# A change to a kernel

A Trainium2 kernel in raw Bass. Each change is traced through the code before it is run; then its result is given, and at the end why.

## The inputs

From the reference program:

~~~python
D_MODEL = 1024
BATCH = 1
SEQ = 512
DEPTH = 2
N_MIXERS = 2
N_POOL_LAYERS = (DEPTH + 1) // 2
N_MLA_LAYERS = DEPTH // 2
POOL_WINDOWS = (2, 4, 8, 16)
N_POOL_GROUPS = len(POOL_WINDOWS)
POOL_GROUP = D_MODEL // N_POOL_GROUPS
N_HEADS = D_MODEL // 128
QK_NOPE_DIM = 128
QK_ROPE_DIM = 64
V_HEAD_DIM = 128
Q_LORA_RANK = 3 * D_MODEL // 8
KV_LORA_RANK = D_MODEL // 8
QK_HEAD_DIM = QK_NOPE_DIM + QK_ROPE_DIM
ROPE_THETA = 10000.0
Q_BLOCK = 128
D_FF = ((8 * D_MODEL // 3 + 255) // 256) * 256
RMS_EPS = 1e-6
DEPTH_2 = 1
N_MIXERS_2 = 4
QBLOCK = 128
NORM_EPS = 1e-6
NEG_BIG = -1e30
F32 = jnp.float32
DA_HEADS = 8
DA_HEAD_DIM = 64
DA_IN_WIDTH = 3 * DA_HEADS * 2 * DA_HEAD_DIM
NSA_HEADS = 16
NSA_KV_GROUPS = 2
NSA_HEAD_DIM = 64
NSA_QBLOCK = 64
CMP_BLOCK = 32
CMP_STRIDE = 16
CMP_HIDDEN = 256
SEL_BLOCK = 64
N_SELECT = 8
WINDOW = 512
NSA_IN_WIDTH = NSA_HEADS * NSA_HEAD_DIM + 6 * NSA_KV_GROUPS * NSA_HEAD_DIM + 3 * NSA_HEADS
GDN_HEADS = 8
GDN_HEAD_DIM = 128
def setup_inputs(seed=0):
    out = dict(first_inputs(seed))
    for name, value in second_inputs(seed + 1).items():
        if name != "x":
            out[name + "_2"] = value
    return out
def setup_inputs(seed=0):
    import zlib
    import numpy as np
    out = dict(_drawn_inputs(seed))
    spreads = {}
    factors = {'mla_q_norm': 8.0,
     'mla_kv_norm': 6.359,
     'norm_ffn_2': 3.616,
     'da_q_norm_2': 3.797,
     'da_k_norm_2': 3.41,
     'da_subln_2': 3.66,
     'moe_b_group_2': 4.746,
     'moe_b_router_2': 7.007}
    for name, (base, spread) in spreads.items():
        noise = np.random.default_rng([zlib.crc32(name.encode()), seed]).standard_normal(out[name].shape)
        drawn = base * np.exp(spread * noise) if base else spread * noise
        out[name] = jnp.asarray(drawn.astype(out[name].dtype))
    for name, factor in factors.items():
        out[name] = (out[name] * factor).astype(out[name].dtype)
    return out
~~~

## The kernel

This version passes the check below. Parts that the changes do not touch are left out, as marked.

~~~python
from contextlib import ExitStack
from dataclasses import dataclass
import numpy as np
import concourse.bass as bass
from concourse import mybir
F32 = mybir.dt.float32
F32R = mybir.dt.float32r
I32 = mybir.dt.int32
U32 = mybir.dt.uint32
ALU = mybir.AluOpType
ACT = mybir.ActivationFunctionType
AX_X = mybir.AxisListType.X
P = 128
S = 512
T = S // P
D = 1024
C = D // P
# ... lines 18 to 20 left out
UNIT = 2048
SLOTS = 2
# ... lines 23 to 34 left out
E = 16
# ... lines 36 to 118 left out
        rest = np.where(inside, 1.0 / win, 0.0) - (s == t)
        s = np.arange(16)[None, :]
        prev = np.where(s + P - win < t, 1.0 / win, 0.0)
        band[:, g * P:(g + 1) * P] = first
        band[:, (4 + g) * P:(5 + g) * P] = rest
        band[:, 8 * P + 16 * g:8 * P + 16 * (g + 1)] = prev
    return out, band
def build_program(nc, stream, experts, x, positions, gains, rows, lams, router, consts, band, out, moe_rows):
    ctx = ExitStack()
    with ctx:
        def sb(name, shape, dt=F32, where=None):
            return (where or ctx).enter_context(nc.sbuf_tensor(name, shape, dt))
        stage_sems = []
        def lasting(name):
            return nc.alloc_semaphore(name)
        def sem(name):
            stage_sems.append(nc.alloc_semaphore(name))
            return stage_sems[-1]
        def recycle():
            nc.clear_and_free_semaphores(list(stage_sems))
            stage_sems.clear()
            nc.all_engine_barrier()
        PS = ctx.enter_context(nc.psum_tensor("PS", [P, 8, 512], F32))
        X = sb("X", [P, T, D])
        cst = sb("cst", [P, CONST_WIDTH])
        gain = sb("gain", [P, GAIN_WIDTH])
        rstd = sb("rstd", [P, 8])
        spare = sb("spare", [P, 8])
        final_row = sb("final_row", [P, D])
        AH = sb("AH", [P, C, S], F32R)
        AL = sb("AL", [P, C, S], F32R)
        wctx = ctx.enter_context(ExitStack())
        raw = sb("raw", [P, SLOTS, UNIT], where=wctx)
        WH = sb("WH", [P, SLOTS, UNIT], F32R, where=wctx)
        WL = sb("WL", [P, SLOTS, UNIT], F32R, where=wctx)
        def const(name):
            a, w = CONST_COLS[name]
            return cst[:, a:a + w]
        def gain_col(name, c=0):
            a, _ = GAIN_COLS[name]
            return gain[:, a + c:a + c + 1]
        ident = const("ident")
        final_row_here = lasting("final_row_here")
        moe_gain_here = lasting("moe_gain_here")
        unit_landed = [lasting(f"unit_landed{k}") for k in range(SLOTS)]
        unit_hi = lasting("unit_hi")
        unit_lo = lasting("unit_lo")
        unit_used = lasting("unit_used")
        def load_unit(sp, u, turn=0):
            v = u + SLOTS * turn
            if u >= SLOTS:
                sp.wait_ge(unit_lo, v - SLOTS + 1)
            src = stream[u, :, :] if isinstance(turn, int) else stream[bass.ds(v, 1), :, :].rearrange("a p n -> p (a n)")
            sp.dma_start(raw[:, u % SLOTS, :], src).then_inc(unit_landed[u % SLOTS], 16)
        def split_hi(act, u, turn=0):
            act.wait_ge(unit_landed[u % SLOTS], 16 * (u // SLOTS + 1) + 16 * turn)
            if u >= SLOTS:
                act.wait_ge(unit_used, u - SLOTS + 1 + SLOTS * turn)
            act.activation(WH[:, u % SLOTS, :], raw[:, u % SLOTS, :], ACT.Copy).then_inc(unit_hi, 1)
        def split_lo(dve, u, turn=0):
            dve.wait_ge(unit_hi, u + 1 + SLOTS * turn)
            dve.tensor_tensor(WL[:, u % SLOTS, :], raw[:, u % SLOTS, :], WH[:, u % SLOTS, :].bitcast(F32),
                              ALU.subtract).then_inc(unit_lo, 1)
        def product(pe, acc, lhs_hi, lhs_lo, rhs_hi, rhs_lo, start, stop):
# ... lines 183 to 188 stand in the diff
                junk = PS[:, 2 * t:2 * t + 2, :].rearrange("p a n -> p (a n)")
            act.activation(junk, X[:, t, :], ACT.Square, accum_out=rstd[:, t:t + 1]).then_inc(b.summed, 1)
        def mean_tile(dve, b, n, t):
            dve.wait_ge(b.summed, n + 1)
            dve.tensor_scalar(rstd[:, t:t + 1], rstd[:, t:t + 1], 1.0 / D, EPS, ALU.mult, ALU.add).then_inc(b.meaned, 1)
        def root_tile(act, b, n, t):
            act.wait_ge(b.meaned, n + 1)
            act.activation(rstd[:, 4 + t:5 + t], rstd[:, t:t + 1], ACT.Sqrt).then_inc(b.rooted, 1)
        def invert_tile(dve, b, n, t):
            dve.wait_ge(b.rooted, n + 1)
            dve.reciprocal(rstd[:, t:t + 1], rstd[:, 4 + t:5 + t]).then_inc(b.inverted, 1)
            dve.wait_ge(b.inverted, n + 1)
        def gain_tile(dve, b, n, t, rows_g, row):
            invert_tile(dve, b, n, t)
            if n >= 2:
                dve.wait_ge(b.turned, n - 1)
            dve.scalar_tensor_tensor(rows_g[:, n % 2, :], X[:, t, :], rstd[:, t:t + 1], row[:, :], ALU.mult,
                                     ALU.mult).then_inc(b.gained, 1)
        def turn_tile(pe, b, n, t, rows_g):
            pe.wait_ge(b.gained, n + 1)
            for c in range(C):
                mm = pe.transpose(PS[:, 2 * t + c // 4, (c % 4) * P:(c % 4 + 1) * P], rows_g[:, n % 2, c * P:(c + 1) * P],
                                  ident)
            mm.then_inc(b.turned, 1)
        def tile_banks(t):
            return PS[:, 2 * t:2 * t + 2, :].rearrange("p a (b s) -> p (a b) s", s=P)
        def tile_hi(act, b, n, t):
            act.wait_ge(b.turned, n + 1)
            act.activation(AH[:, :, t * P:(t + 1) * P], tile_banks(t), ACT.Copy).then_inc(b.hi, 1)
        def tile_lo(dve, b, n, t):
            dve.wait_ge(b.hi, n + 1)
            dve.tensor_tensor(AL[:, :, t * P:(t + 1) * P], tile_banks(t), AH[:, :, t * P:(t + 1) * P].bitcast(F32),
                              ALU.subtract).then_inc(b.lo, 1)
        def norm_sems(tag):
            return NormSems(*[sem(tag + name) for name in ("added", "summed", "meaned", "rooted", "inverted", "gained",
                                                           "turned", "hi", "lo")])
        def through_latent_attention(held):
            tile_here = [sem(f"x_tile{t}_here") for t in range(T)]
            gains_here = sem("gains_here")
            consts_here = sem("consts_here")
            tables_here = sem("pool_tables_here")
            row_here = sem("pool_row_here")
            ffn_row_here = sem("ffn_row_here")
            copied = sem("constants_copied")
            warmed = sem("warmed")
            scaled = sem("pool_scaled")
            pooled = sem("pooled")
            p_hi = sem("pooled_hi")
            p_lo = sem("pooled_lo")
            w_scaled = sem("pool_w_scaled")
            w_hi = sem("pool_w_hi")
            mixed = sem("pool_mixed")
            b = norm_sems("n0")
            f = norm_sems("n1")
            v = norm_sems("n2")
            down_made = sem("f0_tile_made")
            mix_row_here = sem("mla_mix_row_here")
            mla_row_here = sem("mla_row_here")
            rope_in = sem("rope_in")
            angle = sem("angle")
            ct_lo = sem("mla_ct_lo")
            kr_rotated = sem("mla_kr_rotated")
            emptied = [sem("mla_up_emptied_act"), sem("mla_up_emptied_dve")]
            with nc.Block() as block, ExitStack() as tmp:
# ... lines 253 to 286 left out
                def _(act):
# ... lines 288 to 302 left out
                    for c in range(C):
                        w = slice(c * 256, (c + 1) * 256)
                        act.activation(WH[:, 0, w], raw[:, 0, w], ACT.Copy,
# ... lines 306 to 323 left out
                def _(dve):
# ... lines 325 to 329 left out
                    def pooled_lo(t):
                        dve.wait_ge(p_hi, t + 1)
                        dve.tensor_tensor(AL[:, :, t * P:(t + 1) * P], tile_banks(t),
# ... lines 333 to 339 left out
                    for c in range(C):
# ... lines 341 to 345 left out
                        ins = dve.scalar_tensor_tensor(WL[:, 0, w], raw[:, 0, w], gain_col("mix0", c),
                                                       WH[:, 0, w].bitcast(F32), ALU.mult, ALU.subtract)
                    ins.then_inc(unit_lo, 1)
# ... lines 349 to 383 left out
                def _(pe):
# ... lines 385 to 399 left out
                    pe.wait_ge(unit_lo, 1)
                    pe.wait_ge(consts_here, 16)
                    for t in range(T):
                        pe.wait_ge(p_lo, t + 1)
                        for g in range(4):
                            for k in range(2):
                                c = 2 * g + k
                                w = slice(c * 256, (c + 1) * 256)
                                mm = product(pe, PS[:, 2 * t + g // 2, (g % 2) * 256:(g % 2 + 1) * 256],
                                             AH[:, c, t * P:(t + 1) * P], AL[:, c, t * P:(t + 1) * P],
                                             WH[:, 0, w], WL[:, 0, w], k == 0, k == 1)
# ... lines 411 to 444 left out
        def down_by_tiles(pe, u0, n, lhs_hi, lhs_lo, leave, ready, first):
            def unit_into(d, t):
                u = u0 + d
                for f in range(2):
                    for half in range(2):
                        w = slice(f * D + half * 512, f * D + half * 512 + 512)
                        j = 2 * d + f
                        mm = product(pe, PS[:, 2 * t + half, :], lhs_hi[:, j, t * P:(t + 1) * P],
                                     lhs_lo[:, j, t * P:(t + 1) * P], WH[:, u % SLOTS, w], WL[:, u % SLOTS, w],
                                     j == 0, j == 2 * n - 1)
                return mm
            for d in range(n - 2):
                pe.wait_ge(unit_lo, u0 + d + 1)
# ... lines 458 to 464 left out
            pe.wait_ge(unit_lo, u0 + a + 1)
# ... lines 466 to 468 left out
            pe.wait_ge(unit_lo, u0 + b + 1)
# ... lines 470 to 478 left out
        def swiglu(block, tag, u0, silu, FH, FL, entered, meanwhile, leave):
# ... lines 480 to 504 left out
            def _(pe):
                def pair(part, k, tokens):
                    slot = (u0 + part) % SLOTS
                    for c in range(C):
                        w = slice(c * 256 + k * P, c * 256 + k * P + P)
                        mm = product(pe, PS[:, 2 * part + k, tokens], WH[:, slot, w], WL[:, slot, w],
                                     AH[:, c, tokens], AL[:, c, tokens], c == 0, c == C - 1)
                    return mm
                for half in range(2):
                    tokens = slice(half * 256, half * 256 + 256)
                    pe.wait_ge(entered.lo, 2 * half + 2)
                    for part, name, made in ((0, "gate", gate_made), (1, "up", up_made)):
                        pe.wait_ge(unit_lo, u0 + part + 1)
# ... lines 518 to 523 left out
                with nc.Fori(1, n, engines=(mybir.EngineType.PE,), hint_back_edge=True) as i:
                    for part, made, free in ((0, gate_made, gate_free), (1, up_made, up_free)):
                        pe.wait_ge(unit_lo, u0 + part + 1 + 2 * i)
# ... lines 527 to 618 left out
        def mla_down(block, tmp, v, added_made, row_here, row, rows_g, mla_row, mla_row_here, angle, ang, rot, CTH, CTL,
# ... lines 620 to 651 left out
            def _(pe):
                def part(p, n):
                    t = ORDER[n]
                    u = U_MLA + p
                    pe.wait_ge(unit_lo, u + 1)
                    pe.wait_ge(v.lo, n + 1)
                    a, b = MLA_PARTS[p]
                    for c in range(a, b):
                        for side in range(2):
                            w = slice((c - a) * 576 + side * 288, (c - a) * 576 + side * 288 + 288)
                            mm = product(pe, PS[:, 2 * t + side, 0:288], AH[:, c, t * P:(t + 1) * P],
                                         AL[:, c, t * P:(t + 1) * P], WH[:, u % SLOTS, w], WL[:, u % SLOTS, w], c == 0,
# ... lines 664 to 797 left out
        def mla_up(block, tmp, CTH, CTL, ct_lo, last_turn, rot, krot, kr_rotated, QN, QR, KN, KR, V, emptied):
# ... lines 799 to 810 left out
            def bank(n):
# ... lines 812 to 825 left out
            def _(pe):
                for n in range(last + 1):
                    if n >= 8:
                        pe.wait_ge(emptied[n % 2], (n - 8) // 2 + 1)
                    acc = bank(n)
                    u = U_MLA + (3 if n < 4 else 4 if n < 8 else 5 if n < 12 else 6)
                    if n in (0, 4, 8, 12):
                        pe.wait_ge(unit_lo, u + 1)
                    wh, wl = WH[:, u % SLOTS, :], WL[:, u % SLOTS, :]
# ... lines 835 to 867 left out
            def _(act):
                for n in range(0, last + 1, 2):
                    wait_made(act, n)
                    dst, scale = home(n)
                    act.activation(dst, bank(n), ACT.Copy, scale=scale).then_inc(emptied[0], 1)
# ... lines 873 to 875 left out
            def _(dve):
                for n in range(1, last + 1, 2):
                    wait_made(dve, n)
                    dst, scale = home(n)
                    dve.tensor_scalar(dst, bank(n), scale, None, ALU.mult).then_inc(emptied[1], 1)
# ... lines 881 to 1016 left out
        def second_swiglu_and_differential_attention(O, held):
# ... lines 1018 to 1030 left out
            with nc.Block() as block, ExitStack() as later:
                def unit_into(pe, d, t):
                    u = u0 + d
                    for j in (2 * d, 2 * d + 1):
                        for half in range(2):
                            w = slice((j % 2) * D + half * 512, (j % 2) * D + half * 512 + 512)
                            mm = product(pe, PS[:, 2 * t + half, :], AH[:, j, t * P:(t + 1) * P],
                                         AL[:, j, t * P:(t + 1) * P], WH[:, u % SLOTS, w], WL[:, u % SLOTS, w],
# ... lines 1039 to 1041 left out
                def _(pe):
# ... lines 1043 to 1047 left out
                    for d in range(2):
                        pe.wait_ge(unit_lo, u0 + d + 1)
# ... lines 1050 to 1062 left out
                def _(dve):
                    for t in range(T):
                        dve.wait_ge(o_hi, t + 1)
                        dve.tensor_tensor(AL[:, :, t * P:(t + 1) * P], tile_banks(t),
# ... lines 1067 to 1070 left out
                with ExitStack() as tmp:
# ... lines 1072 to 1086 left out
                    def _(pe):
                        pe.wait_ge(unit_lo, u0 + 3)
                        unit_into(pe, 2, 0)
                        unit_into(pe, 2, 1)
                        pe.wait_ge(unit_lo, u0 + 4)
# ... lines 1092 to 1186 left out
        def da_in(block, held, w, v, down_made, mix_row_here, mix_row, rows_g, QK, V, QT, KT, square, ls, unsloped, lam_ready, emptied, qk_emptied):
# ... lines 1188 to 1200 left out
            def bank(b, n):
# ... lines 1202 to 1216 left out
            def _(pe):
                def part_into(b, part, n):
                    t = ORDER[n]
                    u = U_DA + 2 * b + part
                    for k in range(4):
                        c = 4 * part + k
                        cols = slice(k * 512, (k + 1) * 512)
                        mm = product(pe, PS[:, bank(b, n), :], AH[:, c, t * P:(t + 1) * P], AL[:, c, t * P:(t + 1) * P],
                                     WH[:, u % SLOTS, cols], WL[:, u % SLOTS, cols], c == 0, c == C - 1)
                    return mm
                pe.wait_ge(v.lo, 2)
                pe.wait_ge(unit_lo, U_DA + 1)
                part_into(0, 0, 0)
                part_into(0, 0, 1)
                pe.wait_ge(unit_lo, U_DA + 2)
# ... lines 1232 to 1241 left out
                for b in range(1, 6):
                    for part in range(2):
                        pe.wait_ge(unit_lo, U_DA + 2 * b + part + 1)
# ... lines 1245 to 1262 left out
            def _(act):
# ... lines 1264 to 1289 left out
                for b in range(6):
# ... lines 1291 to 1299 left out
                    for k in range(T):
# ... lines 1301 to 1306 left out
                        if b < 4:
                            if n >= 2:
                                act.wait_ge(summed, n - 1)
                            act.activation(square[:, n % 2, :], PS[:, bank(b, k), :], ACT.Square).then_inc(squared, 1)
                            act.activation(QK[:, t, b * 512:(b + 1) * 512], PS[:, bank(b, k), :],
                                           ACT.Copy).then_inc(emptied, 1)
                        else:
                            act.activation(V[:, t, (b - 4) * 512:(b - 3) * 512], PS[:, bank(b, k), :],
# ... lines 1315 to 1485 left out
                head_out(H - 1)
            @block.vector
            def _(dve):
                def sum_squares(h):
                    dve.wait_ge(head_square, 3 * h + 3)
                    dve.tensor_reduce(stat[:, 0, :, h], head_junk[:, :, 0:32], AX_X, ALU.add).then_inc(squared, 1)
                dve.wait_ge(lam_ready, 2)
                for i in range(N + 6):
                    h, q = divmod(i, T)
                    if i < N:
                        w = (q + 1) * P
                        if i >= 2 * T:
                            dve.wait_ge(turned, i - 2 * T + 1)
                        for m in range(2):
                            dve.wait_ge(scored, 2 * i + m + 1)
                            dve.tensor_tensor_reduce(buffer(i, m), PS[:, 2 * (i % 2) + m, 0:w],
                                                     const("alibi")[:, S - w:S], 2.0 ** (-8.0 * (h + 1) / H), -NEG * 1e8,
                                                     ALU.add, ALU.min, least[:, 2 * i + m:2 * i + m + 1]
                                                     ).then_inc(maxed, 1)
                    if q == 2 and 1 <= h <= H:
                        mine = slice(T * (h - 1), T * h)
                        dve.wait_ge(exped, 2 * T * h)
                        dve.reciprocal(factor[:, 1, mine], total[:, 1, mine]).then_inc(factored, 1)
                        dve.wait_ge(factored, 2 * h - 1)
                        dve.scalar_tensor_tensor(factor[:, 0, mine], factor[:, 1, mine], ls[:, 5:6], total[:, 0, mine],
                                                 ALU.mult, ALU.mult).then_inc(factored, 1)
                        dve.wait_ge(factored, 2 * h)
                    j = i - 6
                    if 0 <= j < N:
                        dve.scalar_tensor_tensor(buffer(j, 0), buffer(j, 1), factor[:, 0, j:j + 1], buffer(j, 0),
                                                 ALU.mult, ALU.add).then_inc(combined, 1)
                    if i == 13:
                        split_lo(dve, U_DA_OUT + 1)
                    if q == 3 and h >= 3:
                        sum_squares(h - 3)
                sum_squares(H - 2)
                dve.wait_ge(heads_out, H)
                dve.wait_ge(squared, H - 1)
                last = PS[:, 6 + (H - 1) % 2, :].rearrange("p (q d) -> p q d", q=T)
                for q in range(T):
                    dve.tensor_tensor_reduce(head_junk[:, q, :], last[:, q, :], head_cols(H - 1)[:, q, :], 1.0, 0.0,
                                             ALU.mult, ALU.add, stat[:, 0, q, H - 1:H]).then_inc(squared, 1)
            @block.gpsimd
            def _(pool):
                for h in range(H - 1):
                    pool.wait_ge(heads_out, h + 1)
                    if h:
                        pool.wait_ge(squared, h)
                    pool.tensor_tensor(head_junk[:, :, :], head_cols(h), head_cols(h), ALU.mult).then_inc(head_square, 1)
                    pool.wait_ge(head_square, 3 * h + 1)
                    pool.tensor_tensor(head_junk[:, :, 0:64], head_junk[:, :, 0:64], head_junk[:, :, 64:128],
                                       ALU.add).then_inc(head_square, 1)
                    pool.wait_ge(head_square, 3 * h + 2)
                    pool.tensor_tensor(head_junk[:, :, 0:32], head_junk[:, :, 0:32], head_junk[:, :, 32:64],
                                       ALU.add).then_inc(head_square, 1)
            return scored, weighed
        def da_out(block, O, total, stat, heads_out, squared):
            made = sem("do_made")
            step = sem("do_step")
            rooted = sem("do_rooted")
            normal = sem("do_normal")
            heads_turned = sem("do_turned")
            heads_hi = sem("do_hi")
            heads_lo = sem("do_lo")
            u0 = U_DA_OUT
# ... lines 1551 to 1556 stand in the diff
                                          O[:, t, c * P:(c + 1) * P], ident)
                    mm.then_inc(heads_turned, 1)
            @block.scalar
            def _(act):
                act.activation(spare[:, 3:4], ident[:, 0:1], ACT.Sqrt).then_inc(rooted, 1)
                act.wait_ge(step, 5)
                act.activation(stat[:, 1, :, :], stat[:, 0, :, :], ACT.Sqrt).then_inc(rooted, 1)
                for t in range(T):
                    act.wait_ge(heads_turned, t + 1)
                    act.activation(AH[:, :, t * P:(t + 1) * P], tile_banks(t), ACT.Copy,
                                   scale=gain_col("da_sub")).then_inc(heads_hi, 1)
                for d in range(2, 4):
                    split_hi(act, u0 + d)
            @block.vector
            def _(dve):
                inverse = total[:, 1, :].rearrange("p (h q) -> p q h", q=T)
                first = total[:, 0, :].rearrange("p (h q) -> p q h", q=T)
                def normal_tile(t):
                    o = O[:, t, :].rearrange("p (h d) -> p h d", h=H)
                    dve.tensor_tensor(o, o, stat[:, 1, t, :].unsqueeze(2).broadcast_to([P, H, P]),
                                      ALU.mult).then_inc(normal, 1)
                def lo_tile(t):
                    dve.wait_ge(heads_hi, t + 1)
                    dve.scalar_tensor_tensor(AL[:, :, t * P:(t + 1) * P], tile_banks(t), gain_col("da_sub"),
                                             AH[:, :, t * P:(t + 1) * P].bitcast(F32), ALU.mult,
                                             ALU.subtract).then_inc(heads_lo, 1)
                dve.reciprocal(inverse, first).then_inc(step, 1)
                dve.wait_ge(step, 1)
                dve.scalar_tensor_tensor(first, inverse, 1.0 / P, inverse, ALU.mult, ALU.mult).then_inc(step, 1)
                dve.wait_ge(step, 2)
                dve.wait_ge(squared, H - 1 + T)
                dve.tensor_tensor(stat[:, 0, :, :], stat[:, 0, :, :], first, ALU.mult).then_inc(step, 1)
                dve.wait_ge(step, 3)
                dve.tensor_scalar(stat[:, 0, :, :], stat[:, 0, :, :], EPS, None, ALU.add).then_inc(step, 2)
                dve.wait_ge(rooted, 2)
                dve.reciprocal(stat[:, 0, :, :], stat[:, 1, :, :]).then_inc(step, 1)
                dve.wait_ge(step, 6)
                dve.tensor_tensor(stat[:, 1, :, :], stat[:, 0, :, :], inverse, ALU.mult).then_inc(step, 1)
                dve.wait_ge(step, 7)
                normal_tile(0)
                normal_tile(1)
                lo_tile(0)
                normal_tile(2)
                lo_tile(1)
                normal_tile(3)
                lo_tile(2)
                lo_tile(3)
                for d in range(2, 4):
                    split_lo(dve, u0 + d)
            return made, heads_lo, heads_turned
        def expert_memory():
            m = ExpertMemory()
            n = [0]
            def early(name, shape, dt=F32):
                n[0] += 32 * -(-int(np.prod(shape[1:])) // 8)
                return sb(name, shape, dt)
            m.rows_g = early("moe_rows_g", [P, 2, D])
            m.told = early("route_told", [P, 2, T, ROUNDS * E], F32R)
            m.L = early("route_logits", [P, T, 20])
            m.ahead = early("route_ahead", [P, 2, 10, 4, 4])
            m.rank = early("route_rank", [P, T, 5, 4])
            m.group = early("route_group", [P, T, G])
            m.chosen = early("route_chosen", [P, 2, T, E])
            m.named = early("route_named", [P, 2, T, E])
            m.met = early("route_met", [P, 2 * T, E])
# ... lines 1622 to 1636 left out
            sb("expert_gap", [P, SLOTS * UNIT - n[0] // 4])
# ... lines 1638 to 1658 left out
        def route(block, m, qk_used, weighed, made, heads_lo):
# ... lines 1660 to 1689 left out
            ALF = AL[:, :, :].bitcast(F32)
# ... lines 1691 to 1717 left out
            def _(pe):
                def unit_half(d, t, j, half):
                    u = u0 + d
                    w = slice((j % 2) * D + half * 512, (j % 2) * D + half * 512 + 512)
                    return product(pe, PS[:, 2 * t + half, :], AH[:, j, cols(t)], AL[:, j, cols(t)],
                                   WH[:, u % SLOTS, w], WL[:, u % SLOTS, w], j == 0, j == C - 1)
                def unit_into(d, t):
                    for j in (2 * d, 2 * d + 1):
                        for half in range(2):
                            mm = unit_half(d, t, j, half)
                    return mm
                def turn_x(t, half):
                    pe.wait_ge(added, t + 1 + (half if t == last else 0))
                    for c in range(4 * half, 4 * half + 4):
                        mm = pe.transpose(PS[:, 2 * t + half, cols(c % 4)], X[:, t, cols(c)], ident)
                    mm.then_inc(x_turned, 1)
                def logits(t, half):
                    if t == last and half:
                        pe.wait_ge(copied_last, 1)
                    else:
                        pe.wait_ge(copied, t + 1)
                    for c in range(4 * half, 4 * half + 4):
                        mm = pe.matmul(PS[:, 2 * t, 0:20], m.XT[:, t, c, :], m.wr[:, c, :],
                                       start=(c == 0), stop=(c == C - 1))
                    if half:
                        mm.then_inc(logits_made, 1)
                def table(pair):
                    pe.wait_ge(placed, pair + 1)
                    for k in range(2):
                        for t in (2 * pair, 2 * pair + 1):
                            mm = pe.matmul(PS[:, 3, 0:ROUNDS * E], AL[:, k, cols(t)], m.told[:, pair, 2 * k + t % 2, :],
                                           start=(k + t == 0), stop=(k == 1 and t == last))
                    return mm
                pe.wait_ge(unit_lo, u0 + 2)
                for d in range(2):
                    for t in range(T):
                        if d == 0:
                            pe.wait_ge(heads_lo, t + 1)
                        mm = unit_into(d, t)
                    mm.then_inc(unit_used, 1)
                pe.wait_ge(unit_lo, u0 + 3)
                unit_into(2, 0)
                unit_into(2, 1)
                pe.wait_ge(unit_lo, u0 + 4)
                unit_into(3, 0).then_inc(made, 1)
                unit_into(3, 1).then_inc(made, 1)
                turn_x(0, 0)
                turn_x(0, 1)
                unit_into(2, 2)
                turn_x(1, 0)
                turn_x(1, 1)
                pe.wait_ge(weighted, 1)
                logits(0, 0)
                logits(0, 1)
                unit_into(3, 2).then_inc(made, 1)
                logits(1, 0)
                logits(1, 1)
                unit_into(2, last).then_inc(unit_used, 1)
                pe.wait_ge(tables, 2)
                pe.wait_ge(selected, 2)
                pe.matmul(PS[:, 1, 0:2 * E], m.before_r[:, :], m.both[:, 0:2, :].rearrange("p t e -> p (t e)"),
                          start=True, stop=False)
                pe.matmul(PS[:, 1, E:2 * E], m.ones_r[:, :], m.both[:, 0, :], start=False, stop=True).then_inc(ranked, 1)
                turn_x(2, 0)
                turn_x(2, 1)
                for half in range(2):
                    for j in (6, 7):
                        mm = unit_half(3, last, j, half)
                    mm.then_inc(unit_used if half else made, 1)
                turn_x(last, 0)
                turn_x(last, 1)
                for t in (2, last):
# ... lines 1790 to 1795 stand in the diff
                for back in range(1, T + 1):
                    at = max(0, 2 - back)
                    n = 3 - max(0, back - 2)
# ... lines 1799 to 1811 stand in the diff
                def square(t):
                    act.wait_ge(added, t + 1)
                    act.activation(AL[:, :, cols(t)], X[:, t, :].rearrange("p (c s) -> p c s", s=P), ACT.Square,
                                   accum_out=rstd[:, t:t + 1]).then_inc(summed, 1)
                def square_half(half):
                    act.wait_ge(added, T + half)
                    act.activation(AL[:, 4 * half:4 * half + 4, cols(last)],
                                   X[:, last, half * 512:half * 512 + 512].rearrange("p (c s) -> p c s", s=P), ACT.Square,
                                   accum_out=m.halves[:, half:half + 1]).then_inc(summed, 1)
                def root(t):
                    act.activation(rstd[:, 4 + t:5 + t], rstd[:, t:t + 1], ACT.Sqrt, bias=const("eps"),
                                   scale=1.0 / D).then_inc(rooted, 1)
                for t in range(last):
                    square(t)
                    act.wait_ge(summed, t + 1)
                    root(t)
                    act.wait_ge(x_turned, 2 * t + 2)
                    act.activation(m.XT[:, t, :, :], tile_banks(t), ACT.Copy).then_inc(copied, 1)
                square_half(0)
                act.wait_ge(x_turned, 2 * last + 1)
                act.activation(m.XT[:, last, 0:4, :], PS[:, 2 * last, :].rearrange("p (c s) -> p c s", s=P),
                               ACT.Copy).then_inc(copied, 1)
                square_half(1)
                act.wait_ge(sum_added, 1)
                root(last)
                act.wait_ge(scaled, 2)
                act.wait_ge(inverted, T)
                act.activation(m.rows_g[:, last % 2, :], m.rows_g[:, last % 2, :], ACT.Copy,
                               scale=rstd[:, last:T]).then_inc(gained, 1)
                act.activation(spare[:, 4:5], ident[:, 0:1], ACT.Exp).then_inc(exped, 1)
                act.wait_ge(exp_ready, 1)
                act.activation(m.group_exp[:, :, :], m.group_less[:, :, :], ACT.Exp).then_inc(exped, 1)
                act.wait_ge(exp_ready, 2)
                act.activation(m.second_exp[:, :], m.second_less[:, :], ACT.Exp).then_inc(exped, 1)
            @block.vector
            def _(dve):
                n = [0]
                def then(ins):
                    ins.then_inc(step, 1)
                    n[0] += 1
                    dve.wait_ge(step, n[0])
                def invert(t):
                    dve.wait_ge(rooted, t + 1)
                    dve.reciprocal(rstd[:, t:t + 1], rstd[:, 4 + t:5 + t]).then_inc(inverted, 1)
                    dve.wait_ge(inverted, t + 1)
                def add(t):
                    dve.wait_ge(made, t + 1)
                    dve.tensor_tensor(X[:, t, :], X[:, t, :], PS[:, 2 * t:2 * t + 2, :].rearrange("p a n -> p (a n)"),
                                      ALU.add).then_inc(added, 1)
                def add_half(half):
                    if half:
                        dve.wait_ge(unit_used, u0 + 4)
                    else:
                        dve.wait_ge(made, T)
                    at = slice(half * 512, half * 512 + 512)
                    dve.tensor_tensor(X[:, last, at], X[:, last, at], PS[:, 2 * last + half, :], ALU.add).then_inc(added, 1)
                def gain_half(half):
                    at = slice(half * 512, half * 512 + 512)
                    dve.wait_ge(added, T + half)
                    dve.tensor_tensor(m.rows_g[:, last % 2, at], X[:, last, at], final_row[:, at],
                                      ALU.mult).then_inc(scaled, 1)
                def row(t):
                    if t == 2:
                        dve.wait_ge(rows_stored[0], 32)
                    dve.scalar_tensor_tensor(m.rows_g[:, t % 2, :], X[:, t, :], rstd[:, t:t + 1], final_row[:, :], ALU.mult,
# ... lines 1877 to 1905 left out
                def place(pair):
# ... lines 1907 to 1924 left out
                    for k in range(2):
                        for t in (2 * pair, 2 * pair + 1):
                            at = 4 * pair + 2 * k + t % 2
                            ins = dve.tensor_scalar(AL[:, k, cols(t)], const("iota"), m.slot[:, at:at + 1], None, ALU.is_equal)
# ... lines 1929 to 2006 left out
        def run_experts(block, m, counted, index_ready, weight_ready, rows_stored, x_stored):
            landed = m.landed
            unit_hi = sem("expert_unit_hi")
            unit_lo = sem("expert_unit_lo")
# ... lines 2011 to 2022 left out
            y_free = sem("expert_y_free")
            gather_allowed = sem("expert_gather_allowed")
            scatter_allowed = sem("expert_scatter_allowed")
            table_loaded = sem("expert_table_loaded")
            counts, index, share, h, eraw, WEH, WEL = m.counts, m.index, m.share_now, m.h, m.eraw, m.WEH, m.WEL
            GH, GL = (AH[:, 4 * a:4 * a + 4, :].rearrange("p (u a) (b s) -> p u (a b) s", u=2, s=P) for a in range(2))
            HH, HL = (AL[:, a, :].rearrange("p (k s) -> p k s", s=P) for a in range(2))
            found, y = X[:, 0:2, :], X[:, 2:4, :]
            def rounds_of(engine):
                engine.wait_ge(counted, 1)
                return engine.value_load(counts[0:1, 0:1], min_val=1, max_val=ROUNDS)
            @block.sync
            def _(sp):
                sp.wait_ge(counted, 1)
                final = sp.value_load(counts[0:1, 1:2], min_val=EUNITS // ERAW - 1,
                                      max_val=ROUNDS * EUNITS // ERAW - 1)
                with nc.sync.Fori(0, final) as i:
                    following = (i + 1) % (EUNITS // ERAW)
                    for j in range(ERAW):
                        sp.wait_ge(unit_lo, ERAW * i + j + 1)
                        sp.dma_start(eraw[:, j, :],
                                     experts[bass.ds(following, 1), j, :, :].rearrange("a p n -> p (a n)")
                                     ).then_inc(landed[j], 16)
            @block.tensor
            def _(pe):
                rounds = rounds_of(pe)
                with nc.Fori(0, rounds, engines=(mybir.EngineType.PE,), hint_back_edge=True) as r:
                    def unit(k):
                        pe.wait_ge(unit_lo, EUNITS * r + k + 1)
                        return WEH[:, k % ESLOTS, :], WEL[:, k % ESLOTS, :]
                    def turn_rows(n):
                        pe.wait_ge(row_gathered[n % 2], 128 * r + 16 * (n // 2 + 1))
                        pe.wait_ge(g_lo, E * r + n + 1)
                        for c in range(C):
                            mm = pe.transpose(PS[:, 3 + c // 4, (c % 4) * P:(c % 4 + 1) * P],
                                              found[:, n % 2, c * P:(c + 1) * P], ident)
                        mm.then_inc(rows_turned, 1)
                    def half_up(n, acc, k0, part):
                        wh, wl = unit(k0 + part)
                        for b in range(4):
                            c = 4 * part + b
                            w = slice(b * DE, (b + 1) * DE)
                            mm = product(pe, acc, GH[:, n % 2, c, :], GL[:, n % 2, c, :], wh[:, w], wl[:, w],
                                         c == 0, c == C - 1)
                        mm.then_inc(unit_used, 1)
                    def gate(n, part):
                        if part == 0:
                            pe.wait_ge(g_lo, E * r + n + 2)
                            pe.wait_ge(silued, E * r + n + 1)
                        half_up(n, PS[:, 0, :], gate_unit(n), part)
                    def turn_h(n):
                        pe.wait_ge(h_made, E * r + n + 1)
                        for k in range(DE // P):
                            mm = pe.transpose(PS[:, 2, k * P:(k + 1) * P], h[:, k * P:(k + 1) * P], ident)
                        mm.then_inc(h_turned, 1)
                    def down(n, part):
                        wh, wl = unit(down_unit(n) + part)
                        if part == 0:
                            pe.wait_ge(h_lo, E * r + n + 1)
                            pe.wait_ge(y_made, E * r + n + 1)
                        for k in range(2 * part, 2 * part + 2):
                            for half in range(2):
                                w = slice((k % 2) * D + half * 512, (k % 2) * D + half * 512 + 512)
                                mm = product(pe, PS[:, 5 + half, :], HH[:, k, :], HL[:, k, :], wh[:, w], wl[:, w],
# ... lines 2087 to 2092 stand in the diff
                    for n in range(E):
                        for part in range(2):
# ... lines 2095 to 2101 stand in the diff
                        if n + 2 < E:
                            turn_rows(n + 2)
                        down(n, 1)
            @block.scalar
            def _(act):
                act.activation(spare[:, 5:6], ident[:, 0:1], ACT.Silu).then_inc(table_loaded, 1)
                act.wait_ge(table_loaded, 1)
                rounds = rounds_of(act)
                with nc.scalar.Fori(0, rounds) as r:
                    def hi(k):
                        act.wait_ge(landed[k % ERAW], (EUNITS // ERAW * 16) * r + 16 * (k // ERAW + 1))
                        act.wait_ge(unit_used, EUNITS * r + k + 1)
                        act.activation(WEH[:, k % ESLOTS, :], eraw[:, k % ERAW, :], ACT.Copy).then_inc(unit_hi, 1)
                    def rows_out(n):
                        act.wait_ge(rows_turned, E * r + n + 3)
                        act.activation(GH[:, n % 2, :, :].rearrange("p (a b) s -> p a (b s)", a=2), PS[:, 3:5, :],
                                       ACT.Copy).then_inc(g_hi, 1)
                    def silu(n):
                        act.wait_ge(unit_used, EUNITS * r + gate_unit(n) + 2 + ESLOTS)
                        act.wait_ge(h_turned, E * r + n + 1)
                        act.activation(h[:, :], PS[:, 0, :], ACT.Silu).then_inc(silued, 1)
                    def h_out(n):
                        act.wait_ge(h_turned, E * r + n + 2)
                        act.activation(HH[:, :, :], PS[:, 2, :].rearrange("p (k s) -> p k s", s=P),
                                       ACT.Copy).then_inc(h_hi, 1)
                    def y_out(n):
                        act.wait_ge(unit_used, EUNITS * r + down_unit(n) + 2 + ESLOTS)
                        act.wait_ge(y_free, E * r + n + 1)
                        act.activation(y[:, n % 2, :], PS[:, 5:7, :].rearrange("p a n -> p (a n)"), ACT.Copy,
                                       scale=share[:, n:n + 1]).then_inc(y_made, 1)
                    hi(0)
                    hi(1)
                    hi(2)
                    rows_out(0)
                    hi(3)
                    silu(0)
                    rows_out(1)
                    hi(4)
                    act.wait_ge(weight_ready, r + 1)
                    for n in range(E):
                        if n:
                            y_out(n - 1)
                        after = up_unit(n) + 2
                        if n + 1 < E:
                            hi(after + 1)
                            hi(after + 2)
                            hi(after + 3)
                            h_out(n)
                            hi(after + 4)
                            hi(after + 5)
                            silu(n + 1)
                            if n + 2 < E:
                                rows_out(n + 2)
                                hi(after + 6)
                            else:
                                hi(after + 6)
                        else:
                            hi(after + 1)
                            h_out(n)
                    y_out(E - 1)
            @block.vector
            def _(dve):
                rounds = rounds_of(dve)
                with nc.vector.Fori(0, rounds) as r:
                    def lo(k):
                        dve.wait_ge(unit_hi, EUNITS * r + k + 1)
                        dve.tensor_tensor(WEL[:, k % ESLOTS, :], eraw[:, k % ERAW, :],
                                          WEH[:, k % ESLOTS, :].bitcast(F32), ALU.subtract).then_inc(unit_lo, 1)
# ... lines 2170 to 2258 left out
    for layer, u0 in ((0, U_FFN0), (1, U_FFN1)):
# ... lines 2260 to 2321 left out
~~~

## The check

Each version is built for the chip and then run in the instruction-level simulator with its race detector on. The run must end, and the outputs must be finite and agree with the reference within bounds. A version can fail by a data race, a semaphore race, a deadlock, NaN or inf, wrong values, a read of memory that it has not written, or a refusal by the build. The simulator fills memory that was never written with NaN and refuses most reads of bytes that still belong to an earlier tile.

## Change 1, to the kernel above

~~~diff
--- before.py
+++ after.py
@@ -183,6 +183,9 @@
             pe.matmul(acc, lhs_lo, rhs_hi, start=start, stop=False)
             pe.matmul(acc, lhs_hi, rhs_lo, start=False, stop=False)
             return pe.matmul(acc, lhs_hi, rhs_hi, start=False, stop=stop)
+        def keep_busy(pe, bank, n):
+            for _ in range(n):
+                pe.matmul(PS[:, bank, :], AL[:, 3, 0:P], AL[:, 3, :], start=True, stop=True)
         def square_tile(act, b, n, t, junk=None):
             act.wait_ge(b.added, n + 1)
             if junk is None:
@@ -1551,6 +1554,7 @@
             @block.tensor
             def _(pe):
                 for t in range(T):
+                    keep_busy(pe, 2 * t, (20, 0, 6, 5)[t])
                     pe.wait_ge(normal, t + 1)
                     for c in range(C):
                         mm = pe.transpose(PS[:, 2 * t + c // 4, (c % 4) * P:(c % 4 + 1) * P],
@@ -1790,6 +1794,7 @@
                     logits(t, 0)
                     logits(t, 1)
                 table(0)
+                keep_busy(pe, 0, 5)
                 pe.wait_ge(selected, 3)
                 pe.matmul(PS[:, 5, 0:3 * E], m.before_r[:, :], m.both[:, 2:5, :].rearrange("p t e -> p (t e)"),
                           start=True, stop=False)
@@ -1799,13 +1804,16 @@
                     mm = pe.matmul(PS[:, 5, (3 - n) * E:3 * E], m.ones_r[:, :],
                                    m.both[:, at:at + n, :].rearrange("p t e -> p (t e)"), start=False, stop=(back == T))
                 mm.then_inc(ranked, 1)
+                keep_busy(pe, 0, 9)
                 table(1).then_inc(tabled, 1)
+                keep_busy(pe, 0, 12)
                 pe.wait_ge(weighted_out, 1)
                 for n in range(2 * T):
                     k, t = divmod(n, T)
                     mm = pe.matmul(PS[:, 7, 0:ROUNDS * E], ALF[:, k, cols(t)], m.told_share[:, n, :],
                                    start=(n == 0), stop=(n == 2 * T - 1))
                 mm.then_inc(shares_tabled, 1)
+                keep_busy(pe, 0, 6)
             @block.scalar
             def _(act):
                 act.activation(m.before_r[:, :], const("before"), ACT.Copy).then_inc(tables, 1)
@@ -2087,6 +2095,7 @@
                                              k == 0, k == DE // P - 1)
                         mm.then_inc(unit_used, 1)
                     turn_rows(0)
+                    keep_busy(pe, 0, 8)
                     gate(0, 0)
                     gate(0, 1)
                     turn_rows(1)
@@ -2095,7 +2104,11 @@
                             half_up(n, PS[:, 1, :], up_unit(n), part)
                         if n + 1 < E:
                             gate(n + 1, 0)
+                        if n == E - 1:
+                            keep_busy(pe, 3, 8)
                         turn_h(n)
+                        if n == E - 1:
+                            keep_busy(pe, 3, 5)
                         if n + 1 < E:
                             gate(n + 1, 1)
                         down(n, 0)
~~~

### Trace

1. The hunks, in order.
 - New helper `keep_busy(pe, bank, n)`: n matmuls into all of `PS[:, bank, :]`, stationary `AL[:, 3, 0:P]`, moving `AL[:, 3, :]` (all 512 columns of row 3), `start=True, stop=True`, no wait and no increment.
 - `da_out`, PE loop: before `pe.wait_ge(normal, t + 1)`, counts (20, 0, 6, 5) into banks 0, 2, 4, 6.
 - `route`: 5, 9, 12 and 6 matmuls into bank 0, around the `table` and rank work.
 - `run_experts`, start of a round: 8 into bank 0 after `turn_rows(0)`.
 - `run_experts`, n == 15: 8 and 5 into bank 3, around `turn_h(15)`.

2. Operand legality. `AL` is `sb("AL", [P, C, S], F32R)`, so both operands are float32r in SBUF. `product` already multiplies `AL` slices as stationary and as moving operand. The output is 512 fp32, exactly one 2 KiB bank, which is the limit the Trainium skill sets for one matmul on its PSUM page. Nothing here gives the build a reason to refuse.

3. Does the helper leave accumulation state that a later group depends on? Each call overwrites and clears the bank's bits. The groups that follow in those banks open with their own start (`c == 0`, `k == 0`) or are transposes. No group should be open across a call in its bank: in `route`, bank 0's logits group for t = 0 closes at `logits(0, 1)`, before `table(0)`. In the experts, `gate(0, 0)` opens bank 0 after the call, and bank 3 holds only transposes. This holds.

4. `da_out`, t = 0. PE issues 20 matmuls reading `AL[:, 3, 0:512]`. Which instructions write `AL` in this phase? The printed one is `lo_tile(t)`, whose output is `AL[:, :, t * P:(t + 1) * P]`: all eight rows, row 3 included. `lo_tile(0)` follows `dve.wait_ge(heads_hi, 1)`. ScalarE increments `heads_hi` after `act.wait_ge(heads_turned, 1)`, and PE attaches that increment to the last transpose of t = 0, issued after the 20 matmuls. Matmuls on PE start and complete in program order, so these 20 reads precede the write. The first call is ordered against `lo_tile(0)`. Whether the attention phase keeps other data in `AL` is in lines left out.

5. `da_out`, t = 1. The count is 0, so nothing is emitted. PE waits `normal >= 2`, transposes tile 1 into banks 2 and 3 and raises `heads_turned` to 2.

6. `da_out`, t = 2. PE now issues six matmuls into bank 4, reading `AL[:, 3, 0:128]` as stationary and `AL[:, 3, 0:512]` as moving. What has PE waited for by here? Only `normal >= 1` and `normal >= 2`; the wait for 3 comes after the call. VectorE's order is:

 `normal_tile(0)`, `normal_tile(1)`, `lo_tile(0)`, `normal_tile(2)`, `lo_tile(1)`, ...

 The value `normal == 2` is reached at the end of `normal_tile(1)`, just before `lo_tile(0)`. So `lo_tile(0)`, which writes `AL[:, 3, 0:128]`, is not covered by any wait of PE.

7. Can the order come from the other side, with `lo_tile(0)` held until the six matmuls are done? It needs `heads_hi >= 1`, which needs `heads_turned >= 1`. That count is reached at the end of tile 0's transposes, before tile 1's transposes and therefore before the six matmuls. The next value, 2, is also attached ahead of them; the value that follows them is 3. `lo_tile(0)` needs only 1. Neither direction has a semaphore: read and write of `AL[:, 3, 0:128]` are unordered.

8. Does `heads_lo` help? `lo_tile` increments it, but the printed PE wait on it is in `route` (`pe.wait_ge(heads_lo, t + 1)`), issued after the whole `da_out` PE loop. It does not close the pair. The bytes really overlap: row 3, columns 0 to 127, is in both operands and in `lo_tile(0)`'s output. The engines run independently, so program order on one says nothing about the other.

9. Do they meet in practice? After `normal == 2`, PE needs eight transposes and then six 512-column matmuls, while VectorE goes to `lo_tile(0)` as soon as `heads_hi` is 1. Both sides sit in the same stretch, and the missing edge does not depend on timing.

10. `da_out`, t = 3. Five matmuls follow `normal >= 3`. `normal_tile(2)` comes after `lo_tile(0)` on VectorE, so that semaphore value covers `lo_tile(0)`. `lo_tile(1)` writes columns 128 to 255 after `heads_hi >= 2`, so after `heads_turned == 2`, reached before the five matmuls; PE has no wait for it. This is a second pair of the same kind, through the moving operand.

11. PSUM banks in `da_out`. Bank 6 at t = 3 follows `normal >= 3`, and `normal_tile(0)` depends, through `step`, on `squared`. Bank 4 at t = 2 follows `normal >= 1`. Bank 0 at t = 0 precedes that wait; VectorE's last bank 0 read is at i = 30, and the waits of the last head's PE work are left out, so that one is not decided here.

12. `route`. `AL` row 3 is written by `square(t)` and `square_half(0)`. PE's `logits(last, 0)` waits `copied >= 4`, which ScalarE raises after `square_half(0)`; its wait on `x_turned` alone would not order it, but ScalarE's queue is strict FIFO. `square_half(1)` writes rows 4 to 7, and the `AL` write printed in `place` touches only k = 0 and 1. Row 3 looks quiet here. The VectorE readers of bank 0 are left out in part.

13. Experts. `HH` and `HL` are rows 0 and 1 of `AL`, so row 3 is untouched. Bank 3 at n = 15 follows `gate(15, 0)`, which waited `g_lo >= E * r + 17`, after the last rows left. Bank 0 at a later round follows `turn_h(15)`, behind `h_made`; that the product of `h` comes after `silu(15)` is on lines left out.

14. Weighing. The helper's banks look mostly safe, but its operand is live data in `da_out`. The six matmuls at t = 2 read `AL[:, 3, :]` while `lo_tile(0)` writes its first 128 columns, with no wait either way; t = 3 repeats it against `lo_tile(1)`. The product is junk that nothing uses, so values would stay right and no wait is changed. The race detector is forecast to stop the run at this unordered SBUF read and write.

Verdict before the run: it fails with a data race (chance of passing: 5 in 100).

### Result

The version failed with a data race.

~~~text
RaceCondition: Single-core race (core 0)
WRITE(AL) without proper synchronization with prior op READ(AL) which is PE instruction #5402, but this WRITE is only synchronized with PE instructions through #5388.
Prior Instruction I-6594 :  PE Matmult out=[dt.float32@PS_set+2048:[[4096, 128], [1, 512]]] in=[dt.float32r@AL_set+1536:[[4096, 128], [1, 512]], dt.float32r@AL_set+1536:[[4096, 128], [1, 128]]] start_tensor_calc=True stop_tensor_calc=True tile_size=(128, 128) tile_position=(0, 0) 
Current Instruction I-6655 : DVE TensorScalarPtr wait:S[do_hi]>=1 out=[dt.float32r@AL_set:[[4096, 128], [512, 8], [1, 128]]] in=[dt.float32@PS_set:[[4096, 128], [1, 1024]], dt.float32@gain_set+54:[[55, 128], [1, 1]], dt.float32@AH_set:[[4096, 128], [512, 8], [1, 128]]] op0=AluOpType.mult reverse0=False op1=AluOpType.subtract reverse1=False apply_transpose=False is_tensor_scalar_addr=False is_scalar_tensor_tensor=True is_tensor_tensor_scan=False negate_second_output=False  update:S[do_lo]++1
~~~

## Trying a fix

Steps 6 and 7 found it: `PS_set+2048` is bank 4, so #5402 belongs to the t = 2 call, and `AL_set+1536` is row 3. The VectorE write, waiting `S[do_hi]>=1`, is `lo_tile(0)`, ordered on PE only through #5388. Step 10's pair needs mending too.

~~~diff
--- before.py
+++ after.py
@@ -184,7 +184,7 @@
             pe.matmul(acc, lhs_hi, rhs_lo, start=False, stop=False)
             return pe.matmul(acc, lhs_hi, rhs_hi, start=False, stop=stop)
-        def keep_busy(pe, bank, n):
+        def keep_busy(pe, bank, n, row=AL[:, 3, :]):
             for _ in range(n):
-                pe.matmul(PS[:, bank, :], AL[:, 3, 0:P], AL[:, 3, :], start=True, stop=True)
+                pe.matmul(PS[:, bank, :], row[:, 0:P], row, start=True, stop=True)
         def square_tile(act, b, n, t, junk=None):
             act.wait_ge(b.added, n + 1)
@@ -1554,6 +1554,7 @@
             @block.tensor
             def _(pe):
+                pe.wait_ge(unit_lo, u0 + 2)
                 for t in range(T):
-                    keep_busy(pe, 2 * t, (20, 0, 6, 5)[t])
+                    keep_busy(pe, 2 * t, (20, 0, 6, 5)[t], WH[:, u0 % SLOTS, 0:512])
                     pe.wait_ge(normal, t + 1)
                     for c in range(C):
~~~

In `da_out` the calls now read `WH`, filled before `unit_lo` reaches `u0 + 2`. Its next writer, `split_hi(u0 + 2)`, needs `unit_used >= u0 + 1`, which PE raises only in `route`, so both t = 2 and t = 3 are closed. The new wait repeats `route`'s and its count comes from the attention phase, so deadlock is unlikely. The remaining risk is a hidden fault in the later calls, whose bank readers are partly left out. Chance of passing: 84 in 100.

The patched version passed the check.

The pass confirms that reading `WH` removes both pairs, t = 2 and t = 3; the patched version was not run on a chip. This cures the fault, with counts and banks kept. The t = 0 call was moved too, though by step 4 `lo_tile(0)` already came after it; whether an earlier use of `AL` gave a reason rests on lines left out. `u0 + 2` asks for one more split than the slot read, whose `split_lo` is counted at `u0 + 1`; `route` waits for that same value.

## Why change 1 failed

Rule, from the code and the message: an added read must be ordered against every other engine's write of the bytes it reads, after the writer before it and ahead of the next one, even when its product is junk. Here the edge to the next writer was missing. Before the change, PE's printed loop in `da_out` read `O` and `ident` only, so `lo_tile` needed nothing from PE beyond the transposes that `heads_turned` counts.

On a chip, not run: the junk in bank 4 is fully overwritten by tile 2's transposes, and a read does not alter `AL`. By the code only the checker objects.

The trace in hindsight. Steps 6 and 7 decided it, and they hold.

Steps 10 and 14 are incomplete: `lo_tile(1)` also lacks an edge to the six matmuls at t = 2 (it needs `heads_turned` 2), and `lo_tile(2)` to the five at t = 3 (it needs 3). The patched version has none of these pairs, since `da_out`'s filler no longer reads `AL`.

Steps 4, 11, 12 and 13 left points to unseen lines. The patched version keeps the same banks and counts, so the check accepts bank 0 in `da_out`, `route` and the experts; it proves nothing about the chip. It does not answer step 4's question about earlier data in `AL`, since the t = 0 call no longer reads `AL`.

To carry over. When filler matmuls are added to keep PE busy, treat their operand as a real read: for each call, find the last writer of those columns and the wait that puts the filler after it, and the next writer and the semaphore value, raised by the filler itself, by a later matmul or transpose on PE, or by an explicit drain after it, that this writer waits for, directly or through another engine.
